# A change to a kernel

A Trainium2 kernel in raw Bass. Each change is traced through the code before it is run; then its result is given, and at the end why.

## The inputs

From the reference program:

~~~python
D_MODEL = 1024
BATCH = 1
SEQ = 1024
DEPTH = 1
D_MIX = D_MODEL
HEAD_DIM = 64
N_Q_HEADS = 8
N_KV_HEADS = 2
Q_PER_KV = N_Q_HEADS // N_KV_HEADS
D_ATTN = N_Q_HEADS * HEAD_DIM
D_CONV = D_MIX - D_ATTN
CONV_WIDTH = 31
WINDOW = 128
BLOCK = 128
N_BUCKETS = 32
MAX_EXACT = N_BUCKETS // 2
MAX_DISTANCE = 128
D_FF = int(math.ceil(8 * D_MODEL / 3 / 256) * 256)
EPS = 1e-6
D_Q = N_Q_HEADS * HEAD_DIM
D_KV = N_KV_HEADS * HEAD_DIM
D_IN = D_Q + 2 * D_KV + 2 * D_CONV
CHUNK = 64
Q_BLOCK = 128
MEM_LEN = 256
MLA_HEADS = 4
MLA_Q_RANK = 256
MLA_KV_RANK = 128
MLA_NOPE = 64
MLA_ROPE = 32
MLA_V = 128
ROPE_THETA = 10000.0
FOX_HEADS = 4
FOX_DIM = 64
CHK_HEADS = 4
CHK_DIM = 64
CHK_LEFT = 8
BAND = (CHK_LEFT + 1) * CHUNK
REL_MAX = 128
REL_SIZE = (CHUNK - 1) + REL_MAX + 1
A_WIDTH = MLA_HEADS * MLA_V
B_WIDTH = FOX_HEADS * FOX_DIM
C_WIDTH = CHK_HEADS * CHK_DIM
MIX_WIDTH = A_WIDTH + B_WIDTH + C_WIDTH
IN_WIDTH = sum(IN_SIZES)
CROSS_HEADS = 4
CROSS_DIM = 128
def setup_inputs(seed=0):
    out = dict(first_inputs(seed))
    for name, value in second_inputs(seed + 1).items():
        if name != "x":
            out[name + "_2"] = value
    return out
def setup_inputs(seed=0):
    import zlib
    import numpy as np
    out = dict(_drawn_inputs(seed))
    spreads = {}
    factors = {'attn_sinks': 8.0,
     'q_norm_2': 6.653,
     'norm_cross_2': 8.0,
     'norm_mem_2': 8.0,
     'norm_ffn_2': 2.757}
    for name, (base, spread) in spreads.items():
        noise = np.random.default_rng([zlib.crc32(name.encode()), seed]).standard_normal(out[name].shape)
        drawn = base * np.exp(spread * noise) if base else spread * noise
        out[name] = jnp.asarray(drawn.astype(out[name].dtype))
    for name, factor in factors.items():
        out[name] = (out[name] * factor).astype(out[name].dtype)
    return out
~~~

## The kernel

This version passes the check below. Parts that the changes do not touch are left out, as marked.

~~~python
import math
from contextlib import ExitStack
import numpy as np
import concourse.bass as bass
from concourse import mybir
F32 = mybir.dt.float32
F32R = mybir.dt.float32r
ACT = mybir.ActivationFunctionType
ALU = mybir.AluOpType
AX = mybir.AxisListType
S = 1024
D = 1024
NT = 8
# ... lines 14 to 19 left out
KB = 1024
RT = D ** -0.5
RING = 5
# ... lines 23 to 25 left out
        self.port, self.sem, self.step, self.n, self.at = port, sem, step, 0, {}
    def up(self, key):
        self.n += self.step
        self.at[key] = self.n
        if self.port is not None:
            self.port.newest = (self, key)
        return self.sem, self.step
# ... lines 33 to 41 left out
    def wait_ge(self, signal, key):
        if self.counting:
            return
        value = signal.at[key]
        if self.met.get(signal.sem.name, 0) < value:
            self.met[signal.sem.name] = value
            self.e.wait_ge(signal.sem, value)
    def ends(self, stage):
        self.stage_end[stage] = self.newest
# ... lines 51 to 54 left out
def constants():
    ident = np.eye(128, dtype=np.float32)
# ... lines 57 to 159 left out
        for a, b, at in ((0, 96, 0), (80, 96, 96), (64, 80, 112)):
# ... lines 161 to 188 left out
def build(nc, ctx, I, out_dram):
    BASE = 16512
    off = {"stage": BASE, "wh": BASE + 8 * KB, "wl": BASE + (8 + 4 * RING) * KB}
    off["ah"] = off["wl"] + 4 * RING * KB
    off["al"] = off["ah"] + 32 * KB
    off["extra"] = SCRATCH + 128
# ... lines 195 to 197 left out
    def sb(name, shape, at, dt=F32):
        return nc.alloc_sbuf_tensor_at(name, shape, dt, offset=at)
    def big(name, shape, kb, dt=F32):
        return sb(name, shape, off["big"] + int(kb * KB), dt)
    P = ctx.enter_context(nc.psum_tensor("P", [128, 8, 512], F32))
    PF = P[:, :, :].rearrange("p b n -> p (b n)")
    stage = [sb(f"stage{i}", [128, 1024], off["stage"] + 4 * KB * i) for i in range(2)]
    WH = [sb(f"wh{i}", [128, 1024], off["wh"] + 4 * KB * i, F32R) for i in range(RING)]
    WL = [sb(f"wl{i}", [128, 1024], off["wl"] + 4 * KB * i, F32R) for i in range(RING)]
    WS = [sb(f"ws{i}", [128, 1024], off["wl"] + 4 * KB * i) for i in range(RING)]
    stage += [sb("stage2", [128, 1024], off["sg"]), big("stage3", [128, 1024], 72)]
    AH = sb("ah", [128, 8, 1024], off["ah"], F32R)
    AL = sb("al", [128, 8, 1024], off["al"], F32R)
    SG = [sb(f"sg{i}", [128, 512], off["sg"] + 2 * KB * i) for i in range(2)]
    at = off["small"]
    smalls = {}
    for name, n in (("ident", 128), ("nhalf", 8), ("epsc", 8), ("sinks", 8), ("nsink", 8), ("warm", 8), ("stats", 480),
# ... lines 215 to 217 left out
    ident, nhalf, epsc, sinks, nsink = (smalls[n] for n in ("ident", "nhalf", "epsc", "sinks", "nsink"))
    stats, causal, fbias = smalls["stats"], smalls["causal"], smalls["fbias"]
    ra = smalls["ra"][:, :].rearrange("p (a b) -> p a b", a=2)
    PE, AC, DV, PL = Port(), Port(), Port(), Port()
    SP = Port()
    engines = (PE, AC, DV, PL)
    def signal(port, name, step=1):
        return Signal(port, ctx.enter_context(nc.semaphore(name)), step)
    def landing(name):
        return signal(None, name, 16)
    mm, tp, sc, pv = (signal(PE, "pe_" + n) for n in ("products", "transposes", "scores", "values"))
    wh, ah, cp, ex, sq, gl = (signal(AC, "act_" + n) for n in (
        "weight_hi", "rows_hi", "copies", "exps", "squares", "gates"))
    al, ev, xn, res, mx, sm, tap, zf, wd = (signal(DV, "dve_" + n) for n in (
        "rows_lo", "evacuated", "normed", "residual", "maxima", "small", "taps", "fills", "weight_lo"))
# ... lines 233 to 238 stand in the diff
        "const", "misc", "b1", "b2", "mem", "kv", "gout", "nar", "fb", "rq", "xkv"))
    l_gb, l_xr, l_h, l_ff = ([landing(f"l_{n}{i}") for i in range(2)] for n in ("gb", "xr", "h", "ff"))
    l_stage = [landing(f"l_stage{i}") for i in range(4)]
    l_raw = [landing(f"l_raw{i}") for i in range(12)]
    l_xd = [landing(f"l_xd{i}") for i in range(2)]
    l_t2 = [landing(f"l_t2{i}") for i in range(2)]
    l_x0 = [landing(f"l_x0{i}") for i in range(6)]
    l_sk = [landing(f"l_sk{i}") for i in range(3)]
# ... lines 247 to 253 stand in the diff
                port.wait_ge(*other.stage_end[stage_name])
    h1, h2, h3, h4 = (nc.dram_tensor(n, (S, D), F32, kind="Internal").ap() for n in ("h1", "h2", "h3", "h4"))
# ... lines 256 to 261 left out
    def col(at, n=1):
        return stats[:, at:at + n]
    def norm_cols(p, t):
        return [col(64 * (p % 2) + 8 * t + i) for i in range(8)]
# ... lines 266 to 311 left out
        for before in ring_before[user]:
# ... lines 313 to 335 left out
        before = slot_before[n]
# ... lines 337 to 344 left out
    def load_to(c):
        e = SP.e
        while loaded[0] < min(c + 1, len(plan)):
# ... lines 348 to 351 left out
            if down_name and 28 <= i < 39:
                SP.wait_ge(l_t2[(i - 28) % 2], (down_name, i - 28))
# ... lines 354 to 385 left out
    def claim(b, sig, key):
        if b in held:
            PE.wait_ge(*held[b])
        held[b] = (sig, key)
# ... lines 390 to 394 left out
    def transposes(src, n, key, banks, ready):
        e = PE.e
        for g in range(0, n, 4):
            b, w = banks[g // 4], min(4, n - g)
            claim(b, al, (key, g))
            PE.wait_ge(l_const, "ident")
            PE.wait_ge(*ready)
            for j in range(w):
                i = e.transpose(P[:, b, 128 * j:128 * j + 128], src[:, 128 * (g + j):128 * (g + j) + 128], ident[:, :])
            i.then_inc(*tp.up((key, g)))
    def transposed_hi(n, key, banks, t, k0, free=()):
        e = AC.e
        for g in range(0, n, 4):
            b, w = banks[g // 4], min(4, n - g)
            AC.wait_ge(tp, (key, g))
            for f in free:
                AC.wait_ge(*f)
            e.activation(AH[:, k0 + g:k0 + g + w, 128 * t:128 * t + 128],
                         P[:, b, 0:128 * w].rearrange("p (k c) -> p k c", k=w), ACT.Copy).then_inc(*ah.up((key, g)))
    def transposed_lo(n, key, banks, t, k0):
        e = DV.e
        for g in range(0, n, 4):
            b, w = banks[g // 4], min(4, n - g)
            DV.wait_ge(ah, (key, g))
            e.tensor_tensor(AL[:, k0 + g:k0 + g + w, 128 * t:128 * t + 128],
                            P[:, b, 0:128 * w].rearrange("p (k c) -> p k c", k=w),
                            AH[:, k0 + g:k0 + g + w, 128 * t:128 * t + 128].bitcast(F32),
                            ALU.subtract).then_inc(*al.up((key, g)))
# ... lines 423 to 425 left out
    def columns_group(key, i, th, c, b, freed, rows, nk=8, last=1):
# ... lines 427 to 429 left out
        W, w = WH[c % RING], WL[c % RING]
# ... lines 431 to 436 left out
    def columns_part(key, i, th, c, b, freed, rows, ks):
# ... lines 438 to 441 left out
        W, w = WH[c % RING], WL[c % RING]
# ... lines 443 to 469 left out
    class Pass:
# ... lines 471 to 507 left out
        def sums_act(self, t, free=()):
            if self.g_post is not None:
                s1 = norm_cols(self.p, t)[2]
# ... lines 511 to 526 left out
        def sums_pool(self, t):
            if self.g_post is not None:
                s0, v0, s1, v1, r1 = norm_cols(self.p, t)[0:5]
# ... lines 530 to 598 left out
        kk, at = {"B11": (k, 0), "B21": (4 + k, 0), "B22": (4 + k, 512), "T1": (k, 512)}[op]
        return AH[:, kk, at:at + 512], AL[:, kk, at:at + 512]
    class PairedPass(Pass):
# ... lines 602 to 638 left out
        def turn_act(self, u, banks):
            AC.wait_ge(mm, (self.name, 1, u))
            for i, op in enumerate(("B11", "B21")):
                AC.wait_ge(tp, ((self.name, u), 4 * i))
# ... lines 643 to 647 left out
        def turn_dve(self, u, banks):
            for i, op in enumerate(("B11", "B21")):
                hi, lo = self.part(op, u)
                DV.wait_ge(ah, ((self.name, u), 4 * i))
                DV.e.tensor_tensor(lo, self.whole(op, u), hi.bitcast(F32), ALU.subtract).then_inc(
                    *al.up(((self.name, u), 4 * i)))
        def late_act(self, u):
            AC.wait_ge(tp, ((self.name, u + 4), 4))
# ... lines 656 to 658 left out
        def late_dve(self, u):
# ... lines 660 to 662 left out
            DV.wait_ge(tp, ((self.name, u + 4), 0))
            DV.wait_ge(mm, (self.name, 1, u + 4))
            e.tensor_tensor(t1, b12, self.whole("B11", u), ALU.subtract).then_inc(*ev.up((self.name, "T1", u)))
            DV.wait_ge(ah, (self.name, "B22", u))
# ... lines 667 to 678 left out
        def upper_act(self, op, u):
# ... lines 680 to 682 left out
            if op in ("T2", "T3"):
                AC.wait_ge(tp, ((self.name, 1 if op == "T2" else 3), 4))
            AC.e.activation(self.part(op, u)[0], self.whole(op, u), ACT.Copy).then_inc(*ah.up((self.name, op, u)))
        def lower_dve(self, op, u):
            hi, lo = self.part(op, u)
            DV.wait_ge(ah, (self.name, op, u))
# ... lines 689 to 696 left out
    def rows_pe(ps, base, orders, slot, ready, last_turn=None):
        name, c = ps.name, base
        for j in range(2):
# ... lines 700 to 709 left out
            def claim_tile(t):
                if j == 0:
                    claim(t, ev, (name, "m0", t))
                else:
                    claim(t, *ps.freed(t))
# ... lines 715 to 773 left out
    x0 = [big(f"x0_{i}", [128, 1024], kb) for i, kb in enumerate((56, 60, 64, 68, 80, 84))]
    n0 = [big(f"n0_{i}", [128, 1024], 4 * i) for i in range(4)]
    q1 = big("q1", [128, 4, 1024], 0)
    kp1 = big("kp1", [128, 4, 1024], 16)
    v1 = big("v1", [128, 8, 128], 32)
# ... lines 779 to 785 stand in the diff
    cwt = big("cwt", [128, 4, 34], 86.5)
    hp_split = hp[:, :, :].rearrange("p c (two n) -> p c two n", two=2)
    acc_split = acc[:, :, :].rearrange("p c (two n) -> p c two n", two=2)
    SPLIT = (1, 2, 3)
    odd_taps = {c: sb(f"odd_taps{c}", [128, 513], off["extra"] + 2080 * i) for i, c in enumerate(SPLIT)}
    tap_sums = sb("tap_sums", [128, 4, 16], off["extra"] + 2080 * len(SPLIT))
    def input_loads():
        e = SP.e
        def row(t):
            if t >= 6:
                SP.wait_ge(xn, ("x", t - 6))
            e.dma_start(x0[t % 6][:, :], I["x"][128 * t:128 * t + 128, :]).then_inc(*l_x0[t % 6].up(t))
        e.dma_start(ident[:, :], I["c_ident"]).then_inc(*l_const.up("ident"))
# ... lines 799 to 807 left out
        e.dma_start(cw[0:31, :], I["conv_dw"]).then_inc(*l_cw.up("taps"))
        for i, name in enumerate(("conv_dw_b", "conv_ln_g", "conv_ln_b")):
            e.dma_start(cw[31 + i:32 + i, :], I[name].rearrange("(a n) -> a n", a=1)).then_inc(*l_cw.up(name))
# ... lines 811 to 820 left out
        e.dma_start(sinks[:, :], I["attn_sinks"].partition_broadcast(128)).then_inc(*l_misc.up("all"))
    X_BANKS = {0: (0, 1), 1: (2, 3), 2: (4, 5), 3: (6, 7), 4: (2, 3), 5: (4, 5), 6: (4, 5), 7: (2, 3)}
    TABLES = ((0, 383), (0, 512), (512, 255))
    def table_stores():
        e = AC.e
        for i, (a, n) in enumerate(TABLES):
            AC.wait_ge(ev, ("table", i))
            sk, m, w = (sk1, 8, 384) if i == 0 else (sk2, 4, 768)
            e.dma_start(bass.AP(sk, a, [[16 * w, m], [w, 16], [1, n]]),
                        tables[i][:, :].unsqueeze(1).to_broadcast([m, 16, n])).then_inc(*l_sk[i].up("all"))
# ... lines 831 to 835 left out
    def mixer1_loads():
# ... lines 837 to 840 left out
        for i in range(3):
            SP.wait_ge(l_sk[i], "all")
        skewed_load(b1, sk1, 8, 384, 256, l_b1)
        load_to(first["mem_k"] + 2)
    def x_square(t):
        s = norm_cols(1, t)[5]
        AC.wait_ge(l_x0[t % 6], t)
        if t >= 4:
            AC.wait_ge(tp, (("x", t - 4), 4))
        AC.e.activation(n0[t % 4][:, :], x0[t % 6][:, :], ACT.Square, scale=RT, accum_out=s).then_inc(*sq.up(("x", t)))
# ... lines 851 to 869 left out
    def u_quarter(i, half):
# ... lines 871 to 875 left out
        W, w = WH[c % RING], WL[c % RING]
# ... lines 877 to 881 left out
    def turn_unit_matrix(n):
        PE.wait_ge(l_const, "ident")
        for _ in range(n):
# ... lines 885 to 902 left out
    def mixer1_pe():
# ... lines 904 to 915 left out
        PE.wait_ge(l_cw, "conv_ln_b")
# ... lines 917 to 919 left out
        ins.then_inc(*tp.up("cwt"))
# ... lines 921 to 965 left out
    def split_op(name, c, j):
        e = DV.e
        x_even, x_odd, y_even, y_odd = hp_split[:, c, 0, :], hp_split[:, c, 1, :], acc_split[:, c, 0, :], acc_split[:, c, 1, :]
        t_odd, bias = odd_taps[c], cwt[:, c, 31:32]
# ... lines 970 to 1031 left out
    def mixer1_act():
# ... lines 1033 to 1090 left out
        for i, name in enumerate(KVQ):
# ... lines 1092 to 1095 left out
            if name == "q0":
                for g in range(2):
                    AC.wait_ge(tp, ("v1", g))
                    e.activation(v1[:, 4 * g:4 * g + 4, :], P[:, 2 + g, :].rearrange("p (t d) -> p t d", t=4),
                                 ACT.Copy).then_inc(*cp.up(("v1", g)))
        AC.ends("q3")
    def mixer1_dve():
# ... lines 1103 to 1111 left out
        def glu(c, th):
            DV.wait_ge(gl, ("u", c, th))
            DV.wait_ge(mm, (("u", c), 1, th))
            if c in SPLIT:
                e.tensor_tensor(hp_split[:, c, :, 15 + 256 * th:271 + 256 * th],
                                P[:, u_bank(c, 1, th), :].rearrange("p (n two) -> p two n", two=2),
                                SG[th][:, :].rearrange("p (n two) -> p two n", two=2), ALU.mult).then_inc(*ev.up(("u", c, th)))
# ... lines 1119 to 1133 left out
        DV.wait_ge(tp, "cwt")
# ... lines 1135 to 1165 left out
        e.tensor_scalar(nsink[:, :], sinks[:, :], -1.0, None, ALU.mult).then_inc(*sm.up("nsink"))
# ... lines 1167 to 1181 left out
    def mixer1_pool():
# ... lines 1183 to 1190 left out
        for g in range(2):
            for s_ in range(2):
                z = 64 * (1 - s_)
                ins = PL.e.memset(kp1[z:z + 64, 2 * g + s_, :], 0.0)
        ins.then_inc(*pz.up("kp1"))
        PL.ends("q3")
    MH = sb("mh", [128, 8, 256], off["ah"] + 16 * KB, F32R)
    ML = sb("ml", [128, 8, 256], off["al"] + 16 * KB, F32R)
    mem_sq = sb("mem_sq", [128, 1024], off["ah"] + 16 * KB)
    memx = [sb(f"memx{i}", [128, 1024], off["ah"] + (24 + 4 * i) * KB) for i in range(2)]
    gmem = sb("gmem", [128, 1024], off["al"] + 24 * KB)
    xk_out = sb("xk_out", [128, 4, 256], off["al"] + 28 * KB)
    xv_out = sb("xv_out", [128, 2, 512], off["ah"] + 24 * KB)
    yc1 = [big(f"yc1_{i}", [128, 512], 36 + 2 * i) for i in range(NT)]
    swa = [(n, g) for n in range(NT) for g in range(4)]
    N1 = len(swa)
    conv_at = (21, 22, 23, 24, 25, 26, 27, 28)
    TAPS_AT = {12: 2, 13: 3, 14: 4, **dict.fromkeys(range(15, 21), 5)}
    NORM_BY_DVE = 5
# ... lines 1210 to 1218 stand in the diff
                yield i, ("xk", i - 13)
            if i in (18, 20):
# ... lines 1221 to 1227 stand in the diff
    LOW_AT = {3: first["mem_k"] + 2, 9: first["mem_k"] + 3, 13: first["mem_v"], 15: first["mem_v"] + 1,
              16: first["mem_v"] + 2, 18: first["mem_v"] + 3}
# ... lines 1230 to 1237 stand in the diff
    def mem_cols(i):
        return [col(320 + 3 * i + j) for j in range(3)]
# ... lines 1240 to 1250 left out
    def swa_pe():
        e = PE.e
        def scores(i):
            n, g = swa[i]
            W, b = swa_width(i), i % 2
            claim(b, mx, ("swa", i))
# ... lines 1257 to 1259 left out
            PE.wait_ge(pz, "kp1")
            for j in range(2):
                ins = e.matmul(P[:, b, 256 * j:256 * j + W], q1[:, g, 128 * n:128 * n + 128],
                               kp1[:, 2 * (g // 2) + j, 128 * (n + 1) - W:128 * (n + 1)], start=True, stop=True)
            ins.then_inc(*sc.up(("swa", i)))
        def turns(i):
# ... lines 1266 to 1291 stand in the diff
            if c in SPLIT:
                return acc_split[:, c, tb % 2, at:at + 128]
            return acc[:, c, :].rearrange("p (n two) -> p two n", two=2)[:, tb % 2, at:at + 128]
        def conv_turn(tb):
            b = SWA_BANK["yc", tb]
            claim(b, cp, ("yc", tb))
            for c in range(4):
                PE.wait_ge(tap, ("sum", c, 15) if c in SPLIT else (c, TAPS - 1))
            for c in range(4):
                ins = e.transpose(P[:, b, 128 * c:128 * c + 128], conv_rows(c, tb), ident[:, :])
            ins.then_inc(*tp.up(("yc", tb)))
        def mem_turn(i, g):
            b = SWA_BANK["mem", i, g]
            claim(b, al, ("mem", i, g))
            PE.wait_ge(xn, ("mem", i))
            for j in range(4):
                kk = 4 * g + j
                ins = e.transpose(P[:, b, 128 * j:128 * j + 128], memx[i][:, 128 * kk:128 * kk + 128], ident[:, :])
            ins.then_inc(*tp.up(("mem", i, g)))
        def mem_key(m):
            c, b = first["mem_k"] + m, SWA_BANK["xk", m]
            claim(b, cp, ("xk", m))
            PE.wait_ge(*lows(c))
            PE.wait_ge(al, ("mem", 1, 1))
            W, w = WH[c % RING], WL[c % RING]
            for i in range(8):
                ins = mm3(P[:, b, 0:256], W[:, 128 * i:128 * i + 128], w[:, 128 * i:128 * i + 128], MH[:, i, :],
# ... lines 1319 to 1321 left out
        def mem_value(t):
            b = SWA_BANK["xv", t]
            claim(b, cp, ("xv", t))
# ... lines 1325 to 1327 left out
                ins = mm3(P[:, b, :], MH[:, i, 128 * t:128 * t + 128], ML[:, i, 128 * t:128 * t + 128],
                          WH[c % RING][:, 512 * ii:512 * ii + 512], WL[c % RING][:, 512 * ii:512 * ii + 512], i == 0, i == 7)
# ... lines 1330 to 1344 stand in the diff
                mem_key(i - 13)
            if i in (18, 20):
                mem_value((i - 18) // 2)
            for tb in conv_step(i):
# ... lines 1349 to 1356 stand in the diff
        nb = swa_width(i) // 128
        return pt1[i % 2][:, 0:2 * nb, :], P[:, 3 + i % 2, 0:256 * nb].rearrange("p (k c) -> p k c", c=128)
    def swa_act():
        e = AC.e
        def turned(i):
            if not swa_on_dve(i):
                AC.wait_ge(tp, ("swa", i))
                if i >= 2:
                    AC.wait_ge(pv, ("swa", i - 2))
                out, in_ = swa_pt_view(i)
# ... lines 1367 to 1388 stand in the diff
            if i in SEND_AT:
                send_to(SEND_AT[i])
            for tb in conv_step(i - 3):
# ... lines 1392 to 1394 left out
                e.activation(yc1[tb][:, :], yc1[tb][:, :], ACT.Identity, bias=conv_cols(tb)[4],
                             scale=conv_cols(tb)[3]).then_inc(*cp.up(("yn", tb)))
            for tb in conv_step(i):
                AC.wait_ge(tp, ("yc", tb))
                e.activation(yc1[tb][:, :], P[:, SWA_BANK["yc", tb], :], ACT.Copy).then_inc(*cp.up(("yc", tb)))
            if i in (5, 6):
# ... lines 1401 to 1404 left out
                e.activation(mem_sq[:, :], memx[k][:, :], ACT.Square, scale=RT, accum_out=mem_cols(k)[0]).then_inc(
                    *sq.up(("mem", k)))
            if 8 <= i <= 11:
                k, g = (i - 8) // 2, i % 2
                AC.wait_ge(tp, ("mem", k, g))
                AC.wait_ge(rs, ("mem", 1))
                e.activation(MH[:, 4 * g:4 * g + 4, 128 * k:128 * k + 128],
                             P[:, SWA_BANK["mem", k, g], :].rearrange("p (k c) -> p k c", k=4), ACT.Copy).then_inc(*ah.up(("mem", k, g)))
            if 13 <= i <= 16:
                m = i - 13
                AC.wait_ge(mm, ("xk", m))
                e.activation(xk_out[:, m, :], P[:, SWA_BANK["xk", m], 0:256], ACT.Copy).then_inc(*cp.up(("xk", m)))
            if i in (18, 20):
                t = (i - 18) // 2
                AC.wait_ge(mm, ("xv", t))
# ... lines 1420 to 1426 stand in the diff
        def turned(i):
            if swa_on_dve(i):
                DV.wait_ge(tp, ("swa", i))
# ... lines 1430 to 1483 stand in the diff
                e.tensor_tensor(ML[:, 4 * g:4 * g + 4, 128 * k:128 * k + 128],
# ... lines 1485 to 1494 stand in the diff
                if tb >= NORM_BY_DVE:
                    DV.wait_ge(ro, ("yc", tb))
                    e.tensor_scalar(yc1[tb][:, :], yc1[tb][:, :], conv_cols(tb)[3], conv_cols(tb)[4], ALU.mult,
                                    ALU.add).then_inc(*ev.up(("yn", tb)))
            if i in (7, 8):
                k = i - 7
                DV.wait_ge(rs, ("mem", k))
# ... lines 1502 to 1521 stand in the diff
            if i in SEND_AT and i >= 20:
                low_to(SEND_AT[i])
            for tb in conv_step(i - 1):
                bs, mv, v, r, d = conv_cols(tb)
                inverse_rms(mv[:, 1:2], epsc[:, 0:1], v, r, ("yc", tb), (sm, ("mv", tb)))
# ... lines 1527 to 1530 left out
        PL.ends("swa")
    ZH = big("zh", [128, 4, 1024], 0, F32R)
# ... lines 1533 to 1539 stand in the diff
        claim(b, gl, ("z", th, c))
        for tb in range(4 * th, 4 * th + 4):
            PE.wait_ge(ev if tb >= NORM_BY_DVE else cp, ("yn", tb))
        for j in range(4):
            ins = PE.e.transpose(P[:, b, 128 * j:128 * j + 128], yc1[4 * th + j][:, 128 * c:128 * c + 128], ident[:, :])
        ins.then_inc(*tp.up(("z", th, c)))
    def z_act(th, c):
        cs = slice(512 * th, 512 * th + 512)
        AC.wait_ge(tp, ("z", th, c))
        if th:
            AC.wait_ge(al, ("z", 0, c))
        else:
            AC.wait_ge(mx, ("swa", N1 - 1))
        AC.e.activation(ZS[c][:, :], P[:, LN_BANKS[th][c], :], ACT.Silu, bias=cwt[:, c, 33:34],
                        scale=cwt[:, c, 32:33]).then_inc(*gl.up(("z", th, c)))
        if not z_on_dve(th, c):
            AC.wait_ge(gl, ("z", th, c))
            AC.e.activation(ZH[:, c, cs], ZS[c][:, :], ACT.Copy).then_inc(*ah.up(("z", th, c)))
    def z_on_dve(th, c):
        return th == 0 and c in (0, 2)
    def z_dve(th, c):
        cs = slice(512 * th, 512 * th + 512)
        if z_on_dve(th, c):
            DV.wait_ge(gl, ("z", th, c))
            DV.e.tensor_copy(ZH[:, c, cs], ZS[c][:, :]).then_inc(*ev.up(("z", th, c)))
            DV.wait_ge(ev, ("z", th, c))
        else:
# ... lines 1567 to 1578 stand in the diff
            for m in range(4):
                c, b = first["pw"] + m, PW_BANKS[th][m]
                claim(b, al, ("pw", th, m))
# ... lines 1582 to 1587 left out
                ins.then_inc(*mm.up(("pw", th, m)))
                if th == 1:
# ... lines 1590 to 1598 stand in the diff
        return v.rearrange("p (u n two) -> p u two n", u=2, two=2)
    def conv_order(v):
        return v.rearrange("p (u two n) -> p u two n", u=2, two=2)
    def pw_act():
        e = AC.e
        for th in range(2):
            for m in range(4):
                AC.wait_ge(mm, ("pw", th, m))
                AC.wait_ge(l_kv, "all")
                e.activation(token_order(AH[:, 4 + m, 512 * th:512 * th + 512]), conv_order(P[:, PW_BANKS[th][m], :]),
# ... lines 1609 to 1615 stand in the diff
        AC.ends("mixer1")
        send_to(first["out"] + 1)
    def pw_dve():
        e = DV.e
        for th in range(2):
            for m in range(4):
                cs = slice(512 * th, 512 * th + 512)
                DV.wait_ge(ah, ("pw", th, m))
# ... lines 1624 to 1630 stand in the diff
    def pw_pool():
        low_to(first["out"])
# ... lines 1633 to 1645 left out
    def down_began(name):
        def began(port):
            port.wait_ge(mm, (name, (NF - 1, "S4")))
            port.wait_ge(wl, (name, (NF - 1, "S4")))
            for p in (HF - 2, HF - 1):
                port.wait_ge(l_ff[p % 2], (name, p, 2))
                port.wait_ge(l_t2[p % 2], (name, p))
            port.wait_ge(wd, (name, "d", DOWN_AT["S2", HF - 1]))
        return began
    class DownPass(Pass):
# ... lines 1656 to 1662 left out
        def old_rows(self, t):
            i = ORDER.index(t) % 4
            return (XR + HT)[i], (l_xr + l_xd)[i]
# ... lines 1666 to 1678 left out
        def junk_free(self, port, t):
            before = self.previous(t)
            if before is not None:
                port.wait_ge(*((l_out[before % 4], before) if self.new is None else (tp, ((self.name, before), 4))))
# ... lines 1683 to 1686 left out
        def square(self, t, key, cs, s):
            self.junk_free(AC, t)
            AC.e.activation(self.xn_of(t)[:, cs], CR[t][:, cs], ACT.Square, scale=RT, accum_out=s).then_inc(
# ... lines 1690 to 1694 left out
        def sums_pool(self, t):
            if self.g_post is not None:
                s, v, _, _, r = norm_cols(self.p, t)[0:5]
# ... lines 1698 to 1737 left out
        def squares_pool(self, t):
            _, v0, _, _, _, s2, v2, r2 = norm_cols(self.p, t)
# ... lines 1740 to 1748 left out
        def scaled_half_dve(self, y):
# ... lines 1750 to 1752 left out
            DV.e.tensor_tensor(HT[1][:, cs], CR[3][:, cs], GB[1][:, cs], ALU.mult).then_inc(*sm.up(("last", y)))
        def last_norm_act(self):
            AC.wait_ge(sm, ("last", 0))
            AC.wait_ge(rs, (self.name, "r2", 3))
            AC.e.activation(XN[3][:, 0:512], HT[1][:, 0:512], ACT.Copy, scale=norm_cols(self.p, 3)[7]).then_inc(
                *cp.up("last"))
            AC.wait_ge(cp, "last")
            AC.e.dma_start(out_dram[384:512, 0:512], XN[3][:, 0:512]).then_inc(*l_last.up("last"))
        def last_norm_dve(self):
            DV.wait_ge(sm, ("last", 1))
# ... lines 1763 to 1768 left out
    class LoadedPass(PairedPass):
        def early_loads(self):
# ... lines 1771 to 1773 left out
            for t in range(NT):
                e.dma_start(M0[t][:, :], self.old[128 * t:128 * t + 128, 0:512]).then_inc(*l_raw[t].up((self.name, t)))
# ... lines 1776 to 1790 left out
        def keep_act(self, t):
            self.began(AC)
            AC.wait_ge(ev, (self.name, "m0", t))
            AC.e.activation(self.xn_of(t)[:, 0:512], M0[t][:, :], ACT.Square, scale=RT,
                            accum_out=norm_cols(self.p, t)[0]).then_inc(*sq.up((self.name, "m0", t)))
# ... lines 1796 to 1813 left out
        def squares_act(self, t, free=()):
            h = HT[t % 2][:, 512:1024]
            AC.wait_ge(res, (self.name, t))
            AC.e.activation(self.xn_of(t)[:, 512:1024], h, ACT.Square, scale=RT,
                            accum_out=norm_cols(self.p, t)[5]).then_inc(*sq.up((self.name, "h", t)))
            AC.e.dma_start(self.new[128 * t:128 * t + 128, 512:1024], h).then_inc(*l_h[t % 2].up((self.name, t)))
        def squares_pool(self, t):
            _, v0, _, _, _, s2, v2, r2 = norm_cols(self.p, t)
# ... lines 1822 to 1918 left out
    ES = {u: sb(f"es{i}", [128, 512], off["extra"] + 2 * KB * i) for i, u in enumerate(EARLY_SUMS)}
    ES[2, "S2"] = ES[0, "S2"]
    class Ffn:
# ... lines 1922 to 1994 left out
        def product(self, m, op):
# ... lines 1996 to 2008 left out
            hi, lo, _ = self.halves(m, op)
# ... lines 2010 to 2066 left out
        def upper(self, u):
            m, op = UNITS[u]
            hi, _, total = self.halves(m, op)
# ... lines 2070 to 2109 left out
        def act(self):
# ... lines 2111 to 2171 left out
            turns = ps.early_turns
# ... lines 2173 to 2396 left out
        def down_lower(self, u):
# ... lines 2398 to 2402 left out
            hi, lo, _ = self.weight_place(u)
# ... lines 2404 to 2568 left out
        at = 326 + 8 * (i % 4)
        return col(at, 4), col(at + 4, 4)
    def head_cols(x):
        at = 358 + 2 * (x % 4)
# ... lines 2573 to 2580 left out
    class Heads:
# ... lines 2582 to 2590 left out
        def view(self, x):
            a, b = self.width(x // 4)
            W, p = b - a, self.pairs[x % len(self.pairs)][0]
# ... lines 2594 to 2641 left out
        def pe(self):
            e = PE.e
            freed = mx if self.biased else ex
            for it in range(self.steps()):
# ... lines 2646 to 2665 left out
                if 2 <= it <= self.n + 1:
                    x = it - 2
                    nb = self.view(x)[0] // 128
# ... lines 2669 to 2709 left out
        def copy_turned(self, port, x):
            nb = self.view(x)[0] // 128
# ... lines 2712 to 2727 left out
        def act(self):
            e = AC.e
            self.began(AC)
            for it in range(self.steps()):
# ... lines 2732 to 2738 left out
                if it < self.n:
                    i, h = self.at(it)
                    W, _, src = self.view(it)
# ... lines 2742 to 2748 left out
                    e.activation(dst, dst if self.biased else src, ACT.Exp, bias=head_cols(it)[0],
                                 scale=-1.0 if self.biased else 1.0, accum_out=head_rows(i)[0][:, h:h + 1]).then_inc(*ex.up((self.kind, it)))
# ... lines 2751 to 2761 left out
        def square(self, i):
# ... lines 2763 to 2766 left out
            AC.e.activation(self.junk(i), self.outs[i % len(self.outs)][:, :], ACT.Square, scale=n ** -0.5,
                            accum_out=s).then_inc(*sq.up((self.kind, i)))
        def dve(self):
            e = DV.e
            self.began(DV)
            for it in range(self.steps()):
# ... lines 2773 to 2783 left out
                if i is not None:
                    rsum, rden = head_rows(i)
# ... lines 2786 to 2809 left out
        def maximum(self, x):
            W, _, src = self.view(x)
            DV.wait_ge(sc, (self.kind, x))
            self.mask(x, W, src)
            DV.e.tensor_reduce(head_cols(x)[0], src, AX.X, ALU.max, negate=True).then_inc(*sm.up((self.kind, "nm", x)))
        def negated_maximum(self, x, src, dst, bias):
            if x >= 3:
                DV.wait_ge(*self.last_turn(x - 3))
            DV.e.tensor_tensor_reduce(out=dst, in0=src, in1=bias, scale=1.0, scalar=-NEG, op0=ALU.add, op1=ALU.min,
                                      accum_out=head_cols(x)[0]).then_inc(*mx.up((self.kind, x)))
# ... lines 2820 to 2841 left out
    fk2 = [sb(f"fk2_{i}", [128, 1024], off["extra"] + 4 * KB * i, F32R) for i in range(3)] + [big("fk2_3", [128, 1024], 4, F32R)]
# ... lines 2843 to 2976 left out
    class Chunked(Heads):
# ... lines 2978 to 2980 left out
        turned = [big(f"pt2_{i}", [128, 5, 128], 57.5 + 2.5 * i) for i in range(2)] + [
            sb("pt2_2", [128, 5, 128], off["extra"])]
        pairs_out = [sb(f"po2_{i}", [128, 128], off["extra"] + 3 * KB + 512 * i) for i in range(2)]
# ... lines 2984 to 3009 left out
        def maximum(self, x):
            W, _, src = self.view(x)
            dst, bias = self.probs[x % 3][:, 0:W], b2[:, x % 4, 640 - W:640]
            if W > 512:
                dst, bias = (v_.rearrange("p (a n) -> p a n", a=2) for v_ in (dst, bias))
# ... lines 3015 to 3053 left out
        at = 378 + 6 * (t % 4)
# ... lines 3055 to 3132 left out
        def values(t, piece):
            b, c = fv_bank(t), first["fv"] + piece
            if piece == 0:
                claim(b, cp, ("fv", t))
            PE.wait_ge(*lows(c))
            for ii in range(4):
                p, cs = 4 * piece + ii, slice(256 * ii, 256 * ii + 256)
                ins = mm3(P[:, b, 0:256], AH[:, p, 128 * t:128 * t + 128], AL[:, p, 128 * t:128 * t + 128],
                          WH[c % RING][:, cs], WL[c % RING][:, cs], p == 0, p == 7)
            if piece:
                ins.then_inc(*mm.up(("fv", t)))
# ... lines 3144 to 3166 left out
        def turned(t):
            b, cs = narrow_turn_bank(t), slice(128 * t, 128 * t + 128)
            AC.wait_ge(tp, ("nar", t))
            e.activation(CH[:, :, cs], P[:, b, 0:384].rearrange("p (k c) -> p k c", k=3), ACT.Copy).then_inc(
                *ah.up(("nar", t)))
            e.activation(kpe[64:96, cs], P[64:96, b, 384:512], ACT.Copy)
            e.activation(fl[0:4, cs], P[0:4, b, 384:512], ACT.Copy).then_inc(*cp.up(("nar", t)))
# ... lines 3174 to 3211 left out
        def turned(t):
            b, cs = narrow_turn_bank(t), slice(128 * t, 128 * t + 128)
            DV.wait_ge(ah, ("nar", t))
            DV.wait_ge(cp, ("nar", t))
            e.tensor_tensor(CL[:, :, cs], P[:, b, 0:384].rearrange("p (k c) -> p k c", k=3), CH[:, :, cs].bitcast(F32),
                            ALU.subtract).then_inc(*al.up(("nar", t)))
# ... lines 3218 to 3269 left out
        probs = [sb(f"p3_{i}", [128, 1024], off["ah"] + 4 * KB * i) for i in range(3)]
        turned = [[sb(f"pt3_0{i}", [128, 4, 128], off["ah"] + 12 * KB + 2 * KB * i) for i in range(2)],
                  [sb("pt3_10", [128, 4, 128], off["extra"] + 12 * KB), sb("pt3_11", [128, 4, 128], off["wl"] + 12 * KB)],
                  [sb(f"pt3_2{g}", [128, 4, 128], off["wh"] + (16 - 2 * g) * KB) for g in range(2)]]
# ... lines 3274 to 3480 left out
        probs = [sb(f"p4_{i}", [128, 1024], off["extra"] + 4 * KB * i) for i in range(3)]
        turned = [[big(f"pt4_{i}{g}", [128, 4, 128], (24, 32)[g] + 2 * i) for g in range(2)] for i in range(2)]
# ... lines 3483 to 3610 left out
        turned = [big(f"pt5_{i}", [128, 2, 128], 3 + i) for i in range(2)]
# ... lines 3612 to 3800 left out
~~~

## The check

Each version is built for the chip and then run in the instruction-level simulator with its race detector on. The run must end, and the outputs must be finite and agree with the reference within bounds. A version can fail by a data race, a semaphore race, a deadlock, NaN or inf, wrong values, a read of memory that it has not written, or a refusal by the build. The simulator fills memory that was never written with NaN and refuses most reads of bytes that still belong to an earlier tile.

## Change 1, to the kernel above

~~~diff
--- before.py
+++ after.py
@@ -233,6 +233,7 @@
     wl, rs, ro, pz = (signal(PL, "pool_" + n) for n in ("weight_lo", "inverse_roots", "rope", "fills"))
     ws = signal(PL, "pool_weight_sums")
     su = signal(DV, "dve_weight_sums")
+    nr = signal(PL, "pool_normalised")
     l_cw = landing("l_cw")
     l_last = landing("l_last")
     l_const, l_misc, l_b1, l_b2, l_mem, l_kv, l_gout, l_nar, l_fb, l_rq, l_xkv = (landing("l_" + n) for n in (
@@ -247,7 +248,7 @@
     l_out = [landing(f"l_out{i}") for i in range(4)]
     signals = [mm, tp, sc, pv, wh, ah, cp, ex, sq, gl, al, ev, xn, res, mx, sm, tap, zf, wd, wl, rs, ro, pz, ws, l_const,
                l_misc, l_b1, l_b2, l_mem, l_kv, l_gout, l_nar, l_fb, l_rq, l_xkv, *l_stage, *l_gb, *l_xr, *l_h,
-               *l_x0, l_cw, l_last, *l_sk, *l_out, *l_ff, *l_raw, *l_t2, *l_xd, su]
+               *l_x0, l_cw, l_last, *l_sk, *l_out, *l_ff, *l_raw, *l_t2, *l_xd, su, nr]
     def after(port, stage_name):
         for other in engines:
             if stage_name in other.stage_end:
@@ -779,7 +780,8 @@
     hp = big("hp", [128, 4, 1054], 36)
     acc = big("acc", [128, 4, 1024], 52.5)
     b1 = big("b1", [128, 8, 256], 68.5)
-    s1 = [big(f"s1_{i}", [128, 2, 256], 76.5 + 2 * i) for i in range(3)]
+    s1 = [big(f"s1_{i}", [128, 2, 257], 76.5 + 2.5 * i) for i in range(2)] + [
+        sb(f"s1_{i}", [128, 2, 257], off["extra"] + 10592 + 2080 * (i - 2)) for i in (2, 3)]
     v1t = big("v1t", [128, 1024], 76.5)
     pt1 = [big(f"pt1_{i}", [128, 4, 128], 82.5 + 2 * i) for i in range(2)]
     tables = [big(f"table{i}", [m, n], kb) for i, (m, n, kb) in enumerate(((8, 383, 72), (4, 512, 73.5), (4, 255, 35)))]
@@ -1210,9 +1212,7 @@
     def conv_step(i):
         return [tb for tb, at in enumerate(conv_at) if at == i]
     def swa_steps():
-        for i in range(N1 + 3):
-            if i >= 9 and i % 4 == 1:
-                yield i, ("swa", i // 4 - 2)
+        for i in range(N1 + 4):
             if 8 <= i <= 11:
                 yield i, ("mem", (i - 8) // 2, i % 2)
             if 13 <= i <= 16:
@@ -1221,7 +1221,6 @@
                 yield i, ("xv", (i - 18) // 2)
             for tb in conv_step(i):
                 yield i, ("yc", tb)
-        yield N1 + 3, ("swa", 7)
     SWA_BANK = {key: (7, 2)[x % 2] for x, (_, key) in enumerate(swa_steps())}
     SEND_AT = {7: first["mem_k"] + 3, 12: first["mem_v"], 14: first["mem_v"] + 1, 15: first["mem_v"] + 2,
                17: first["mem_v"] + 3, 20: first["pw"], 22: first["pw"] + 1, 24: first["pw"] + 2, 26: first["pw"] + 3}
@@ -1230,8 +1229,8 @@
     def swa_width(i):
         return 128 if swa[i][0] == 0 else 256
     def swa_rows(n):
-        at = 128 + 48 * (n % 3)
-        return [col(at + 8 * i, 8) for i in range(6)]
+        at = 128 + 24 * (n % 3)
+        return [col(at + 8 * i, 8) for i in range(3)]
     def conv_cols(tb):
         at = 280 + 10 * (tb % 4)
         return col(at, 6), col(at + 6, 2), col(at + 8), col(at + 9), col(272 + tb)
@@ -1266,26 +1265,25 @@
             W, b = swa_width(i), 3 + i % 2
             nb = W // 128
             claim(b, *((ev if swa_on_dve(i) else cp), ("swa_pt", i)))
-            PE.wait_ge(ex, ("swa", i))
+            PE.wait_ge(nr, ("swa", i))
             for j in range(2):
                 for kb in range(nb):
                     ins = e.transpose(P[:, b, 128 * (nb * j + kb):128 * (nb * j + kb) + 128],
-                                      s1[i % 3][:, j, 128 * kb:128 * kb + 128], ident[:, :])
+                                      s1[i % 4][:, j, 128 * kb + 1:128 * kb + 129], ident[:, :])
             ins.then_inc(*tp.up(("swa", i)))
         def values(i):
             n, g = swa[i]
             nb, b = swa_width(i) // 128, 5 + n % 2
             if g == 0:
-                claim(b, ev, ("swa_o", n))
+                claim(b, al, (("swa", n), 0))
             PE.wait_ge(*((ev if swa_on_dve(i) else cp), ("swa_pt", i)))
             for gg in range(2):
                 PE.wait_ge(cp, ("v1", gg))
-            for j in range(2):
-                h = 2 * g + j
-                for kb in range(nb):
-                    ins = e.matmul(P[:, b, 64 * h:64 * h + 64], pt1[i % 2][:, nb * j + kb, :],
-                                   v1[:, n + 1 - nb + kb, 64 * (g // 2):64 * (g // 2) + 64], start=kb == 0,
-                                   stop=kb == nb - 1)
+            for kb in range(nb):
+                for j in range(2):
+                    ins = e.matmul(P[64 * j:64 * j + 64, b, 128 * g:128 * g + 128],
+                                   v1[:, n + 1 - nb + kb, 64 * (g // 2):64 * (g // 2) + 64],
+                                   pt1[i % 2][:, nb * j + kb, :], start=kb == 0, stop=kb == nb - 1)
             ins.then_inc(*pv.up(("swa", i)))
         def conv_rows(c, tb):
             at = 64 * (tb - tb % 2)
@@ -1330,15 +1328,13 @@
             ins.then_inc(*mm.up(("xv", t)))
             for q in range(4):
                 chunk_done[first["mem_v"] + q] = (mm, ("xv", 1))
-        for i in range(N1 + 3):
+        for i in range(N1 + 4):
             if i < N1:
                 scores(i)
-            if 2 <= i <= N1 + 1:
-                turns(i - 2)
-            if i >= 3:
-                values(i - 3)
-            if i >= 9 and i % 4 == 1:
-                o_turn(i // 4 - 2)
+            if 3 <= i <= N1 + 2:
+                turns(i - 3)
+            if i >= 4:
+                values(i - 4)
             if 8 <= i <= 11:
                 mem_turn((i - 8) // 2, i % 2)
             if 13 <= i <= 16:
@@ -1349,8 +1345,7 @@
                 conv_turn(tb)
             for c in Z_AT.get(i, ()):
                 z_turn(0, c)
-    def o1s(n):
-        return SG[n % 2]
+        PE.ends("swa")
     def swa_on_dve(i):
         return (i % 2 == 0 and i > 22) or i in (4, 5, N1 - 1)
     def swa_pt_view(i):
@@ -1367,22 +1362,20 @@
                 e.activation(out, in_, ACT.Copy).then_inc(*cp.up(("swa_pt", i)))
         def exps(i):
             n, g = swa[i]
-            W, s = swa_width(i), s1[i % 3]
-            rsum, esum, nm, es = swa_rows(n)[0:4]
+            W, s = swa_width(i), s1[i % 4]
+            rsum, nm = swa_rows(n)[0:2]
             AC.wait_ge(mx, ("swa", i))
+            AC.wait_ge(pz, ("sink", i))
             for j in range(2):
-                ins = e.activation(s[:, j, 0:W], s[:, j, 0:W], ACT.Exp, bias=nm[:, 2 * g + j:2 * g + j + 1], scale=-1.0,
-                                   accum_out=rsum[:, 2 * g + j:2 * g + j + 1])
+                ins = e.activation(s[:, j, 0:W + 1], s[:, j, 0:W + 1], ACT.Exp, bias=nm[:, 2 * g + j:2 * g + j + 1],
+                                   scale=-1.0, accum_out=rsum[:, 2 * g + j:2 * g + j + 1])
             ins.then_inc(*ex.up(("swa", i)))
-            if g == 3:
-                AC.wait_ge(sm, ("swa_es", n))
-                e.activation(esum, es, ACT.Exp).then_inc(*ex.up(("swa_es", n)))
-        for i in range(N1 + 3):
-            if 2 <= i <= N1 + 1:
-                turned(i - 2)
+        for i in range(N1 + 4):
+            if 3 <= i <= N1 + 2:
+                turned(i - 3)
             if i < N1:
                 exps(i)
-            if i >= 9 and i % 4 == 1:
+            if i >= 8 and i % 4 == 0:
                 o_act(i // 4 - 2)
             if i == N1 - 1:
                 e.activation(smalls["warm"][:, 1:2], nhalf[:, 0:1], ACT.Silu)
@@ -1420,7 +1413,7 @@
                 e.activation(xv_out[:, t, :], P[:, SWA_BANK["xv", t], :], ACT.Copy).then_inc(*cp.up(("xv", t)))
             if i >= N1:
                 z_act(0, i - N1)
-        z_act(0, 3)
+        o_act(7)
         AC.ends("swa")
     def swa_dve():
         e = DV.e
@@ -1430,54 +1423,43 @@
                 DV.wait_ge(pv, ("swa", i - 2))
                 out, in_ = swa_pt_view(i)
                 e.tensor_copy(out, in_).then_inc(*ev.up(("swa_pt", i)))
-        def outputs(n):
-            rsum, esum = swa_rows(n)[0:2]
-            den, rden = swa_rows(n)[4:6]
-            DV.wait_ge(ex, ("swa", 4 * n + 3))
-            DV.wait_ge(ex, ("swa_es", n))
-            e.tensor_tensor(den, rsum, esum, ALU.add).then_inc(*sm.up(("swa_den", n)))
-            DV.wait_ge(sm, ("swa_den", n))
-            e.reciprocal(rden, den).then_inc(*sm.up(("swa_rden", n)))
-            DV.wait_ge(sm, ("swa_rden", n))
-            DV.wait_ge(pv, ("swa", 4 * n + 3))
-            if n >= 2:
-                DV.wait_ge(tp, (("swa", n - 2), 0))
-            e.tensor_tensor(o1s(n)[:, :].rearrange("p (h d) -> p h d", h=8),
-                            P[:, 5 + n % 2, :].rearrange("p (h d) -> p h d", h=8),
-                            rden.unsqueeze(2).to_broadcast([128, 8, 64]), ALU.mult).then_inc(*ev.up(("swa_o", n)))
+        def inverse_sums(i):
+            n, g = swa[i]
+            rsum, _, rden = swa_rows(n)
+            DV.wait_ge(ex, ("swa", i))
+            if i >= 12:
+                DV.wait_ge(nr, ("swa", i - 12))
+            e.reciprocal(rden[:, 2 * g:2 * g + 2], rsum[:, 2 * g:2 * g + 2]).then_inc(*sm.up(("swa_rden", i)))
         def maxima(i):
             n, g = swa[i]
-            W, b, s = swa_width(i), i % 2, s1[i % 3]
-            nm, es = swa_rows(n)[2:4]
+            W, b, s = swa_width(i), i % 2, s1[i % 4]
+            nm = swa_rows(n)[1]
             DV.wait_ge(sc, ("swa", i))
             DV.wait_ge(l_b1, "all")
             DV.wait_ge(sm, "nsink")
-            if i >= 3:
-                DV.wait_ge(tp, ("swa", i - 3))
+            if i >= 4:
+                DV.wait_ge(tp, ("swa", i - 4))
             elif i < 2:
                 DV.wait_ge(tp, ("v1", 1))
             for j in range(2):
-                ins = e.tensor_tensor_reduce(out=s[:, j, 0:W], in0=P[:, b, 256 * j:256 * j + W],
+                ins = e.tensor_tensor_reduce(out=s[:, j, 1:W + 1], in0=P[:, b, 256 * j:256 * j + W],
                                              in1=b1[:, 2 * g + j, 256 - W:256], scale=1.0,
                                              scalar=nsink[:, 2 * g + j:2 * g + j + 1], op0=ALU.add, op1=ALU.min,
                                              accum_out=nm[:, 2 * g + j:2 * g + j + 1])
             ins.then_inc(*mx.up(("swa", i)))
-            if g == 3:
-                DV.wait_ge(mx, ("swa", i))
-                e.tensor_tensor(es, nm, sinks[:, :], ALU.add).then_inc(*sm.up(("swa_es", n)))
         def conv_stat(tb):
             bs, mv = conv_cols(tb)[0:2]
             DV.wait_ge(cp, ("yc", tb))
             e.bn_stats(bs, yc1[tb][:, :]).then_inc(*sm.up(("bn", tb)))
             DV.wait_ge(sm, ("bn", tb))
             e.bn_aggr(mv, bs).then_inc(*sm.up(("mv", tb)))
-        for i in range(N1 + 3):
+        for i in range(N1 + 4):
             if i < N1:
                 maxima(i)
+            if 1 <= i <= N1:
+                inverse_sums(i - 1)
             if i in LOW_AT and i > 15:
                 low_by_dve_to(LOW_AT[i])
-            if i == 10:
-                o_dve(0)
             if 9 <= i <= 12:
                 k, g = (i - 9) // 2, (i - 9) % 2
                 DV.wait_ge(ah, ("mem", k, g))
@@ -1485,10 +1467,10 @@
                                 P[:, SWA_BANK["mem", k, g], :].rearrange("p (k c) -> p k c", k=4),
                                 MH[:, 4 * g:4 * g + 4, 128 * k:128 * k + 128].bitcast(F32),
                                 ALU.subtract).then_inc(*al.up(("mem", k, g)))
-            if i > 10 and i % 4 == 2:
+            if i >= 9 and i % 4 == 1:
                 o_dve(i // 4 - 2)
-            if 2 <= i <= N1 + 1:
-                turned(i - 2)
+            if 3 <= i <= N1 + 2:
+                turned(i - 3)
             for tb in conv_step(i - 1):
                 conv_stat(tb)
             for tb in conv_step(i - 3):
@@ -1502,20 +1484,36 @@
                 e.scalar_tensor_tensor(memx[k][:, :], memx[k][:, :], mem_cols(k)[2], gmem[:, :], ALU.mult,
                                        ALU.mult).then_inc(*xn.up(("mem", k)))
             some_taps(2 * len(taps) if i == max(TAPS_AT) else TAPS_AT.get(i, 0))
-            if i == N1 + 2:
-                z_dve(0, 1)
-                z_dve(0, 2)
-            if i == N1 + 2:
-                z_dve(0, 3)
-            if i >= 3 and swa[i - 3][1] == 3:
-                outputs(swa[i - 3][0])
             if i in LOW_AT and i <= 15:
                 low_by_dve_to(LOW_AT[i])
-            if i == N1 + 1:
-                z_dve(0, 0)
+            if i > N1:
+                z_dve(0, i - N1 - 1)
+        z_dve(0, 3)
+        o_dve(7)
         DV.ends("swa")
     def swa_pool():
-        for i in range(N1 + 3):
+        def sink_column(i):
+            if i < 2:
+                PL.wait_ge(tp, ("v1", 1))
+            if i >= 4:
+                PL.wait_ge(ex, ("swa", i - 4))
+            PL.wait_ge(sm, "nsink")
+            g = swa[i][1]
+            PL.e.tensor_copy(s1[i % 4][:, :, 0:1], nsink[:, 2 * g:2 * g + 2].unsqueeze(2)).then_inc(*pz.up(("sink", i)))
+        def normalised(i):
+            (n, g), W = swa[i], swa_width(i)
+            p = s1[i % 4][:, :, 1:W + 1]
+            PL.wait_ge(sm, ("swa_rden", i))
+            PL.e.tensor_tensor(p, p, swa_rows(n)[2][:, 2 * g:2 * g + 2].unsqueeze(2).to_broadcast([128, 2, W]),
+                               ALU.mult).then_inc(*nr.up(("swa", i)))
+        PL.wait_ge(pz, "kp1")
+        for i in range(2):
+            sink_column(i)
+        for i in range(N1 + 4):
+            if i < N1 - 2:
+                sink_column(i + 2)
+            if 1 <= i <= N1:
+                normalised(i - 1)
             if i in (5, 6):
                 s, v, r = mem_cols(i - 5)
                 inverse_rms(s, epsc[:, 0:1], v, r, ("mem", i - 5), (sq, ("mem", i - 5)))
@@ -1533,7 +1531,7 @@
     ZL = big("zl", [128, 4, 1024], 16, F32R)
     ZS = [big(f"zs{c}", [128, 512], 68.5 + 2 * c) for c in range(4)]
     LN_BANKS = ((2, 0, 1, 3), (5, 6, 7, 0))
-    Z_AT = {N1: (0,), N1 + 1: (1, 2), N1 + 2: (3,)}
+    Z_AT = {N1 + c: (c,) for c in range(4)}
     PW_BANKS = ((4, 1, 2, 3), (4, 5, 6, 7))
     def z_turn(th, c):
         b = LN_BANKS[th][c]
@@ -1567,12 +1565,12 @@
             DV.wait_ge(ah, ("z", th, c))
         DV.e.tensor_tensor(ZL[:, c, cs], ZS[c][:, :], ZH[:, c, cs].bitcast(F32), ALU.subtract).then_inc(
             *al.up(("z", th, c)))
-    def o_turn(n):
-        transposes(o1s(n), 4, ("swa", n), (SWA_BANK["swa", n],), (ev, ("swa_o", n)))
     def o_act(n):
-        transposed_hi(4, ("swa", n), (SWA_BANK["swa", n],), n, 0)
+        AC.wait_ge(pv, ("swa", 4 * n + 3))
+        AC.e.activation(AH[:, 0:4, 128 * n:128 * n + 128], P[:, 5 + n % 2, :].rearrange("p (k c) -> p k c", k=4),
+                        ACT.Copy).then_inc(*ah.up((("swa", n), 0)))
     def o_dve(n):
-        transposed_lo(4, ("swa", n), (SWA_BANK["swa", n],), n, 0)
+        transposed_lo(4, ("swa", n), (5 + n % 2,), n, 0)
     def pw_pe():
         e = PE.e
         for th in range(2):
@@ -1590,9 +1588,6 @@
                     chunk_done[c] = (mm, ("pw", 1, m))
                 if (th, m) == (0, 0):
                     for k in range(4):
-                        if k == 2:
-                            o_turn(7)
-                            PE.ends("swa")
                         z_turn(1, k)
         PE.ends("mixer1")
     def token_order(v):
@@ -1609,7 +1604,6 @@
                              ACT.Copy).then_inc(*ah.up(("pw", th, m)))
                 if (th, m) == (0, 0):
                     z_act(1, 0)
-                    o_act(7)
                     for c in range(1, 4):
                         z_act(1, c)
                     send_to(first["out"])
@@ -1624,7 +1618,6 @@
                 e.tensor_tensor(token_order(AL[:, 4 + m, cs]), conv_order(P[:, PW_BANKS[th][m], :]),
                                 token_order(AH[:, 4 + m, cs].bitcast(F32)), ALU.subtract).then_inc(*al.up(("pw", th, m)))
                 if (th, m) == (0, 0):
-                    o_dve(7)
                     for c in range(4):
                         z_dve(1, c)
         DV.ends("mixer1")
~~~

### Trace

1. Hunks in order.
- A new Pool signal `nr` is created and added to `signals`.
- `s1` grows from three `[128,2,256]` tiles to four `[128,2,257]`: two at big 76.5 and 79.0 KiB, two at `extra`+10592 and +12672.
- `swa_steps` loses its ("swa", n) entries, so `SWA_BANK` alternates 7, 2 over mem, xk, xv and yc only.
- `swa_rows` shrinks to three 8-column groups.
- `turns` waits on `nr`. `values` writes transposed output to partitions 64j of banks 5 and 6, and its claim is on `al`.
- The loops run to N1+4 = 36 trips, with turns and values one trip later. `o_turn` and `o1s` go, and `PE.ends("swa")` moves.
- ACT exponentiates W+1 columns. DVE gets `inverse_sums`. Pool gets `sink_column` and `normalised`.
- z steps are one per trip. `o_act` and `o_dve` read banks 5 and 6 directly, and number 7 moves out of the pw stage.

2. Space. One `s1` tile is 2·257·4 = 2056 bytes. `s1_0` ends near 78.51 KiB, and `s1_1` spans 79.0 to 81.01, below `pt1` at 82.5. In `extra`, `s1_2` spans 10592 to 12648 and `s1_3` spans 12672 to 14728. `tap_sums` ends at 6240+256 = 6496, so no printed tenant of this stage meets them. The size of `extra`, and what sits at 6496 to 10592, are left out; a total cannot be formed.

3. Are the first writes of the tiles ordered behind old tenants? For i<2 both `maxima` and `sink_column` wait `tp ("v1", 1)`, covering `v1t`. `s1_1` also touches `x0_4` (80 to 84), whose readers fed the projections that precede the v1 turn. For i = 2 and 3 the tiles lie in `extra`; no printed mixer1 tile reaches 10592.

4. Is the sink arithmetic right? `maxima` leaves s = -(logit) in columns 1..W and nm = min(nsink, s) = -max. Column 0 receives `nsink` = -sink. ACT computes exp(-s + nm), so column 0 gives exp(sink - max), and `accum_out` already holds the full denominator. The removed `es`, `esum` and `den` computed the same sum. At i=0, W=128: columns 0..128 are read, column 0 from Pool and 1..128 from DVE. At i=4, W=256: `maxima` writes 1..256 of the same tile. No unwritten byte is read.

5. Orders on `s1[i%4]`. ACT waits `mx (i)` and `pz ("sink", i)`. `sink_column(i)` waits `ex (i-4)`, so the earlier exp has finished with column 0. `normalised` and the PE transposes touch only columns 1 onward; in flat elements the sink writes 0 and 257, while DVE writes 1..256 and 258..513. These are adjacent but disjoint bytes, so their lack of mutual order harms nothing. `normalised(i)` waits `sm ("swa_rden", i)`, which follows DVE's wait on `ex (i)`. `turns(i)` waits `nr (i)`. `maxima(i)` waits `tp (i-4)`, covering all previous users of columns 1..W.

6. Columns of stats. Starts are 128, 152 and 176, the end is 200, below the conv columns from 272. Could ACT's `rsum` for i+12 overwrite a value still being read? `maxima(i+4)` waits `tp (i)`, which follows `nr (i)` and hence the reciprocal; `exps(i+12)` waits `mx (i+12)`, issued later on DVE. `rden` reuse has `DV.wait_ge(nr, ("swa", i - 12))`. Old `nm` readers finished by `ex (i)`, on which `inverse_sums(i)` waits. Both reuses are ordered.

7. Pool operands: `tensor_copy` is `[128,2,1]` to `[128,2,1]`, and `tensor_tensor` is `[128,2,W]` times a broadcast `[128,2,W]`; all are in SBUF, none in PSUM. The Trainium skill's warning on consecutive Pool instructions concerns partitions written by another core; here each partition feeds only itself. `nsink` arrives from DVE behind `sm "nsink"`.

8. The product in `values`. Stationary `v1[...]` is [128 keys, 64], moving `pt1` is [128 keys, 128 queries], output is [64,128]. Head h = 2g+j lands at partition 64j, column block g; attention index 64h+d = 128g+64j+d is exactly row 64j+d of chunk g. `o_act` reads bank 5+n%2 as four chunks into `AH[:, 0:4, 128n..]`, so the layout matches the former transpose.

9. Accumulation order is now kb outside, j inside, so two groups are open together in one bank. Does the second start erase the first? j=0 covers quadrants 0 and 1, j=1 covers 2 and 3. The Trainium skill's PSUM page says a first matmul clears the bank only for the quadrants it writes, and groups in different quadrants are independent. Earlier g columns are already complete and their data is not cleared. The pairs are different column tiles, not row tiles, so sharing the bank is allowed, and a start at partition 64 is one of the allowed column positions.

10. Banks 5 and 6. `values(4n)` claims `al (("swa", n), 0)`; `transposed_lo(4, ("swa", n), (5 + n % 2,), ...)` increments that key after waiting `ah` of the same key from `o_act`. ACT waits `pv (4n+3)`, so PE writing, ACT reading and DVE reading are in series. In pw, `z_turn(1,0)` on bank 5 waits `al` for n=6 and `z_turn(1,1)` on bank 6 for n=7. AH chunks 0..3 end at 16 KiB, where `MH` begins; earlier projections precede `pv` in PE order.

11. Progress, first trips. Pool writes sinks 0 and 1 before the loop, then 2, 3 and so on. Trip 3 of PE: `scores(3)`, `turns(0)` needing `nr (0)` from Pool trip 1, after DVE trip 1's reciprocal, after ACT trip 0. Trip 4: `values(0)` needs ACT's `turned(0)` of trip 3. `maxima(4)` needs `tp (0)`, PE trip 3. Nothing closes a circle.

12. Middle trips. Trip 7: DVE `turned(4)` needs `tp (4)`, PE trip 7, whose `scores(7)` needs `mx (5)` and whose `turns(4)` needs `nr (4)` from Pool trip 5. Trip 8: `o_act(0)` needs `pv (3)` from PE trip 7, and `mem_turn` needs DVE's trip 7. `o_dve(0)` runs at DVE trip 9; `values(8)` needs it at PE trip 12. Pool's `sink_column(i+2)` needs `ex (i-2)`, an older trip.

13. Last trips. PE 34: `turns(31)` needs `nr (31)`, Pool 32. DVE 34: `turned(31)`, then `z_dve(0,1)` whose ACT work is at 33. PE 35: `values(31)`, `z_turn(0,3)` on bank 3 behind `swa_pt 30`. ACT 35: `z_act(0,3)`, then `o_act(7)` on `pv (31)`. DVE: `z_dve(0,3)`, `o_dve(7)`. z counts are 0..3 on each engine. z writes to old `q1`, `kp1` and `b1` follow `mx (31)`. `PE.ends("swa")` follows `values(31)` and `z_turn(0,3)`, and the other engines' ends follow number 7.

14. Bank alternation: mem(0,0) takes 7, mem(0,1) takes 2, and so on; every use goes through `claim`, so the new parity needs no other edit. Unprinted uses of the removed `tp (("swa", n), 0)` or `ev ("swa_o", n)` cannot be checked.

15. No fault survived. The riskiest new access is the pair of interleaved groups at partitions 0 and 64 of one bank, closed by the quadrant rule with `start=kb == 0`; next is the sink column, closed by `AC.wait_ge(pz, ("sink", i))`. Remaining doubt lies in unseen tenants of `extra`. A pass is expected.

Verdict before the run: it passes the check (chance of passing: 80 in 100).

### Result

The version passed the check. It also gave the right result on a Trainium2 chip.

## Why change 1 passed

A near version failed with a data race:

~~~text
RaceCondition: Serialization hazard (Pool instruction with Q7 core 0 writing SBUF partitions 64-79 then Pool instruction with Q7 core 4 writing SBUF partitions 64-79): the earlier instruction is Pool instruction #25 and engine Pool is only synchronized with Pool instructions through #22 when the current instruction issues; two Q7 cores both reading, or both writing, the same 16 SBUF partitions at the same time can corrupt data and hang the Pool engine (seen on trn2 hardware). Make the Pool engine wait for the earlier instruction's completion before it issues the current one.
Earlier instruction:
[cut]
~~~

From that version to this one:

~~~diff
--- before.py
+++ after.py
@@ -1507,4 +1507,5 @@
             PL.e.tensor_tensor(p, p, swa_rows(n)[2][:, 2 * g:2 * g + 2].unsqueeze(2).to_broadcast([128, 2, W]),
                                ALU.mult).then_inc(*nr.up(("swa", i)))
+        PL.wait_ge(pz, "kp1")
         for i in range(2):
             sink_column(i)
~~~

The easiest place to break is Pool's first new instruction. `mixer1_pool` ends with memsets of `kp1[z:z + 64, ...]`, with z going 64, 0, 64, 0. In a Pool compute instruction the Q7 cores count from the operand's start partition, so a memset starting at 64 has core 0 writing partitions 64-79. `sink_column`'s `tensor_copy` starts at partition 0, so core 4 writes 64-79. The bytes differ, but the message's rule is about two cores on the same 16 partitions at once.

`PL.wait_ge(pz, "kp1")`, placed before the first `sink_column`, keeps this right. The increment sits on the last memset (z = 0). That memset starts at partition 0 and uses the same cores 0 to 3 as the z = 64 ones, so each core has finished its earlier share.

The near version lacked only this line. `sink_column`'s own waits for i < 2, `tp ("v1", 1)` and `sm "nsink"`, are PE and DVE signals. The message finds Pool synchronized only through #22, with #25 outstanding. Instruction #25 is likely a z = 64 memset and the later one a `sink_column` copy; the cut message does not name them.

The trace in hindsight. The forecast was right, but the line that mattered was never examined: the trace does not mention `PL.wait_ge(pz, "kp1")`. Step 7 closed the Pool question with "here each partition feeds only itself". That is true of the data flow, yet it omits the neighbouring memsets starting at partition 64, where core 0 writes 64-79 before core 4 does in `sink_column`.

Steps 4, 5, 8, 9 and 10 do hold: the sink sum, the `s1` orders, the transposed layout, the quadrant rule and banks 5 and 6. The byte sums in step 2 and the trip counts in steps 11 to 13 recount correctly. Step 13's closing clause, that the other engines' ends follow number 7, holds for ACT and DVE only: the printed `swa_pool` does no number 7 work.

Steps 2 and 3 left the tenants of `extra` open, and step 14 the unprinted uses of removed keys; the pass settles these for the checker.

To carry over. When new Pool work follows Pool instructions with another start partition, map each one's Q7 cores from its own start and check that Pool waits for the earlier one's completion, even if the bytes differ.
